# A change to a kernel

A Trainium2 kernel in raw Bass. Each change is traced through the code before it is run; then its result is given, and at the end why.

## The inputs

From the reference program:

~~~python
D_MODEL = 2048
BATCH = 1
SEQ = 256
DEPTH = 2
MEM_TOKENS = 256
EPS = 1e-6
ROPE_THETA = 10000.0
Q_BLOCK = 128
MLA_HEADS = D_MODEL // 256
QK_NOPE_DIM = 128
QK_ROPE_DIM = 64
QK_HEAD_DIM = QK_NOPE_DIM + QK_ROPE_DIM
V_HEAD_DIM = 128
Q_LORA_RANK = D_MODEL // 4
KV_LORA_RANK = D_MODEL // 8
MLA_WIDTH = MLA_HEADS * V_HEAD_DIM
CONV_WIDTH = D_MODEL // 4
CONV_K = 3
MEM_HEADS = 4
MEM_HEAD_DIM = D_MODEL // 16
MEM_WIDTH = MEM_HEADS * MEM_HEAD_DIM
MIX_WIDTH = MLA_WIDTH + CONV_WIDTH + MEM_WIDTH
IN_SPLITS = (Q_LORA_RANK, KV_LORA_RANK, QK_ROPE_DIM, CONV_WIDTH, CONV_WIDTH, CONV_WIDTH, MEM_WIDTH, MIX_WIDTH)
IN_COLS = Q_LORA_RANK + KV_LORA_RANK + QK_ROPE_DIM + 3 * CONV_WIDTH + MEM_WIDTH + MIX_WIDTH
DEPTH_2 = 1
GRID_W = 64
CTX_LEN = 256
N_MIXERS = 3
N_MOD = 6
MLP_HIDDEN = 4 * D_MODEL
NORM_EPS = 1e-6
FNET_GROUPS = 8
FNET_GROUP_DIM = D_MODEL // FNET_GROUPS
HGRN_EXPAND = 128
HGRN_HEADS = D_MODEL // HGRN_EXPAND
HGRN_DK = HGRN_EXPAND
HGRN_CHUNK = 16
def setup_inputs(seed=0):
    out = dict(first_inputs(seed))
    for name, value in second_inputs(seed + 1).items():
        if name != "x":
            out[name + "_2"] = value
    return out
def setup_inputs(seed=0):
    import zlib
    import numpy as np
    out = dict(_drawn_inputs(seed))
    spreads = {}
    factors = {'q_norm_g': 8.0, 'kv_norm_g': 8.0, 'mem_norm_g': 8.0, 'b_mod_2': 6.4, 'norm_g_2': 4.31}
    for name, (base, spread) in spreads.items():
        noise = np.random.default_rng([zlib.crc32(name.encode()), seed]).standard_normal(out[name].shape)
        drawn = base * np.exp(spread * noise) if base else spread * noise
        out[name] = __import__('jax').numpy.asarray(drawn.astype(out[name].dtype))
    for name, factor in factors.items():
        out[name] = (out[name] * factor).astype(out[name].dtype)
    return out
~~~

## The kernel

This version passes the check below. Parts that the changes do not touch are left out, as marked.

~~~python
from contextlib import ExitStack
import concourse.bass as bass
from concourse import mybir
F32 = mybir.dt.float32
F32R = mybir.dt.float32r
I32 = mybir.dt.int32
BF16 = mybir.dt.bfloat16
ALU = mybir.AluOpType
ACT = mybir.ActivationFunctionType
AX_X = mybir.AxisListType.X
P = 128
D = 2048
SEQ = 256
MT = SEQ // P
KT = D // P
DEPTH = 2
HEADS, NOPE, ROPE, VD = 8, 128, 64, 128
# ... lines 18 to 33 left out
UNITW = 2048
RAW = 4
HIR = 4
AHEAD = 3
GROUPS = (
# ... lines 39 to 45 left out
UNIT_AT = [sum(g[3] for g in GROUPS[:i]) for i in range(NG + 1)]
LU = UNIT_AT[-1]
LH = 2 * LU
H_AT = [2 * u for u in UNIT_AT]
G_OF = {name: i for i, name in reversed(list(enumerate(g[0] for g in GROUPS)))}
# ... lines 51 to 65 left out
def dve_reads(l, g):
    return l * len(DVE_READS) + sum(r <= g for r in DVE_READS)
# ... lines 68 to 73 left out
def stage_end(step):
    return min(s + 8 for s in BY_TOKEN if step < s + 8)
# ... lines 76 to 91 stand in the diff
MOD_UNITS = 192
# ... lines 93 to 103 stand in the diff
        if s % 8:
            yield FN_H + s
# ... lines 106 to 119 left out
def mod_plan():
    units, sums, free = {}, {}, -1
    for step in mod_slots():
# ... lines 123 to 125 left out
        if len(units) in MOD_LAST:
# ... lines 127 to 129 left out
            sums[free] = MOD_LAST.index(len(units))
    return units, sums
# ... lines 132 to 140 stand in the diff
TURN_PARTS = (6.28125, 0.001934051513671875, 1.255422830581665e-06, 2.430840251310684e-10)
def half_of(step):
# ... lines 143 to 146 left out
def build_program(nc, x, memt, positions, small, w_in, w_uq, w_ukv, w_mk, w_mv, w_o, post_g,
# ... lines 148 to 150 left out
    with ctx:
        origin = nc.sbuf_base + (-nc.sbuf_base) % 64
        def at(name, shape, kb, dt=F32):
            return nc.alloc_sbuf_tensor_at(name, shape, dt, offset=origin + int(kb * 1024))
        def sem(name):
            return ctx.enter_context(nc.semaphore(name))
# ... lines 157 to 159 left out
        raw = [at(f"raw{i}", [P, UNITW], 64 + 8 * i) for i in range(RAW)]
        wlo = [at(f"wlo{i}", [P, UNITW], 64 + 8 * i, F32R) for i in range(RAW)]
        whi = [at(f"whi{i}", [P, UNITW // 2], 96 + 4 * i, F32R) for i in range(HIR)]
        X = at("X", [P, MT, D], 112)
        A = 128
# ... lines 165 to 178 left out
        otok = at("otok", [P, MT, D], A + 12)
# ... lines 180 to 198 left out
        memx = at("memx", [P, KT, SEQ], 48)
        msq = at("msq", [P, KT, SEQ], 32)
        memh = at("memh", [P, 8, SEQ], A + 28, F32R)
        meml = at("meml", [P, 8, SEQ], A + 36, F32R)
# ... lines 203 to 206 left out
        rowb = at("rowb", [P, D], A + 52)
        cross = at("cross", [P, CT, SEQ], A + 4)
        xhalf = [at(f"xhalf{i}", [P, 2, SEQ], 60 + 2 * i) for i in range(2)]
        pre = at("pre", [P, CT, SEQ], A + 28)
# ... lines 211 to 216 stand in the diff
        early = [at(f"early{i}", [P, 4, 1024], kb, F32R) for i, kb in enumerate((0, 32, 0))]
        m = A + 77
        ident = at("ident", [P, P], m)
# ... lines 220 to 226 stand in the diff
        A1 = at("A1", [P, KT], m + 1.5625)
        S1 = at("S1", [P, KT], m + 1.625)
# ... lines 229 to 231 left out
        sc = at("sc", [P, 96], m + 1.96875)
# ... lines 233 to 235 left out
        OM, OR = 46, 48
# ... lines 237 to 240 left out
        banks = ctx.enter_context(nc.psum_tensor("banks", [P, 8, 512], F32))
        flat_banks = banks.rearrange("p b n -> p (b n)")
        acc = [flat_banks[:, 1024 * i:1024 * (i + 1)] for i in range(2)]
        M = [banks[:, 4 + i, :] for i in range(4)]
        pair = [flat_banks[:, 1024 * i:1024 * (i + 1)] for i in range(4)]
        MODCOL = 480
# ... lines 247 to 256 stand in the diff
        ones_set, pow_set = sem("ones_set"), sem("pow_set")
        rope_step, ang_ready, sin_ready, c_exp, cv_step = map(sem, ("rope_step", "ang_ready", "sin_ready", "c_exp", "cv_step"))
        sq_step, pool_step = sem("sq_step"), sem("pool_step")
        mem_sq, mem_add, mem_sum, mem_ss, mem_rstd, mem_rot, mem_T, mem_row, mem_hi, mem_lo = map(sem, (
            "mem_sq", "mem_add", "mem_sum", "mem_ss", "mem_rstd", "mem_rot", "mem_T", "mem_row", "mem_hi", "mem_lo"))
        x_ss, x_rstd, x_xn, x_T, x_hi, x_lo = map(sem, ("x_ss", "x_rstd", "x_xn", "x_T", "x_hi", "x_lo"))
# ... lines 263 to 265 left out
        kpe_T, swap_in, rope_prod, rope_out, conv_step = map(sem, ("kpe_T", "swap_in", "rope_prod", "rope_out", "conv_step"))
# ... lines 267 to 271 left out
        mod_used, mod_T, mod_out = map(sem, ("mod_used", "mod_T", "mod_out"))
        r_ready, r_T, rows_ready, rows_out = map(sem, ("r_ready", "r_T", "rows_ready", "rows_out"))
        row_in = [sem(f"row_in{i}") for i in range(2)]
        token_done, row_out, x_part = map(sem, ("token_done", "row_out", "x_part"))
        csx_ready, ab_ps, ab_out, ab_val, f_ps, f_pq, f_mix, f_hi, f_lo = map(sem, (
            "csx_ready", "ab_ps", "ab_out", "ab_val", "f_ps", "f_pq", "f_mix", "f_hi", "f_lo"))
# ... lines 278 to 284 stand in the diff
            return ap.rearrange("p h n -> p (h n)")
        def load_unit(sp, u, dst, src):
            if u >= RAW:
                sp.wait_ge(half_used, 2 * (u - RAW) + 2)
# ... lines 289 to 295 stand in the diff
            return raw[u % RAW][:, 0:nk * n].rearrange("p (k n) -> p k n", k=nk)
        def hi_part(step, n):
            for i, s in enumerate(BY_TOKEN):
# ... lines 299 to 301 left out
        def split_hi(act, step):
            u, n = step // 2, half_of(step)
            arrived, n_in = loaded(step)
            act.wait_ge(arrived, n_in)
            if step >= HIR:
                act.wait_ge(half_used, free_after(step))
            nc.scalar.activation(hi_part(step, n), raw[u % RAW][:, (step % 2) * n:(step % 2) * n + n],
                                 ACT.Copy).then_inc(hi_ready, 1)
        def split_lo(dve, step):
            u, n = step // 2, half_of(step)
            dve.wait_ge(hi_ready, step + 1)
            part = slice((step % 2) * n, (step % 2) * n + n)
            nc.vector.tensor_tensor(wlo[u % RAW][:, part], raw[u % RAW][:, part],
                                    hi_part(step, n).bitcast(F32), ALU.subtract).then_inc(lo_ready, 1)
        def mm(o, a, b, start, stop):
            return nc.tensor.matmul(o, a, b, start=start, stop=stop, skip_group_check=True)
        def halves(step, width, nk):
            n = nk * width
            hi = hi_part(step, n).rearrange("p (k n) -> p k n", n=width)
            lo = wlo[step // 2 % RAW][:, (step % 2) * n:(step % 2) * n + n].rearrange("p (k n) -> p k n", n=width)
            return hi, lo
        def fm_half(step, ps, act_in, cols, k0, nk, first, last, width, only=None):
            hi, lo = halves(step, width, nk)
            ah, al = act_in
            for kk in only or range(nk):
                k = k0 + kk
                for t, col in enumerate(cols):
                    o = ps[:, t * SEQ:(t + 1) * SEQ]
                    mm(o, col(hi[:, kk, :]), ah[:, k, :], first and kk == 0 and t % 2 == 0, False)
                    mm(o, col(hi[:, kk, :]), al[:, k, :], False, False)
                    w = mm(o, col(lo[:, kk, :]), ah[:, k, :], False, last and kk == nk - 1)
            return w
        def tm_half(step, ps, act_in, k0, nk, first, last, width, tokens=range(MT)):
            hi, lo = halves(step, width, nk)
# ... lines 336 to 347 left out
        def fp_half(step, ps, k0, nk, first, last):
            hi, lo = halves(step, 256, nk)
# ... lines 350 to 356 left out
        def pair_half(step, b0, k0, nk, first, last):
            hi, lo = halves(step, 512, nk)
# ... lines 359 to 365 left out
        def ukv_half(step, ps, k, first, last):
            hi, lo = halves(step, 512, 1)
# ... lines 368 to 381 left out
        four = [lambda w, t=t: w[:, t * P:(t + 1) * P] for t in range(4)]
# ... lines 383 to 390 left out
        def _(sp):
            mem_w = (w_mk, w_mv)
            def load_mods(step):
                for s in (step, step + 1):
                    if s in MOD_AT:
                        j = MOD_AT[s]
                        if j >= MRING:
                            sp.wait_ge(mod_used, j - MRING + 1)
                        col, groups, j0 = MOD_PASS[pass_of(j)]
                        n, k = P // groups, (j - j0) * (P // groups)
                        sp.dma_start(modw[j % MRING][:, :], w_mod[k:k + n, col:col + 1024 * groups].rearrange(
                            "n (e c) -> n e c", e=groups)).then_inc(mod_in[j % MRING], 16)
            def load_mem(b):
# ... lines 404 to 413 stand in the diff
                       "gate": (w_in[l], C_GATE), "wo": (w_o[l], 0)}
                for g, (name, kind, width, units, nk) in enumerate(GROUPS):
                    for i in range(units):
# ... lines 417 to 423 stand in the diff
                            if l == 0 and i == 3:
                                sp.dma_start(ident[:, :], consts).then_inc(ident_in, 16)
                                sp.dma_start(cv[:, 0:KT], cvec).then_inc(c_in, 16)
                                sp.dma_start(ropev[:, :], rope_c).then_inc(rope_in, 16)
# ... lines 428 to 435 stand in the diff
                                load_mem(b)
                        else:
                            w, c0 = src[name]
                            if name == "gate":
                                of = g - G_OF[name]
# ... lines 441 to 465 left out
            for q in range(4):
                for n in range(8):
                    for i in range(4):
                        u = ML_H // 2 + 32 * q + 4 * n + i
# ... lines 470 to 480 stand in the diff
            nc.gpsimd.memset(sc[:, POW:POW + 2], -0.5).then_inc(pow_set, 1)
            nc.gpsimd.memset(sc[:, EPSC:EPSC + 2], EPS).then_inc(pow_set, 1)
            nc.gpsimd.memset(sc[:, PS:PS + 16], EPS).then_inc(pow_set, 1)
            nc.gpsimd.memset(sc[:, XP:XP + 8], EPS).then_inc(pow_set, 1)
# ... lines 485 to 512 left out
        def _(act):
# ... lines 514 to 524 left out
            def x_squares(stage, t):
                for c in range(2):
                    act.wait_ge(x_new, 2 + 4 * stage + 2 * t + c + 1)
                    nc.scalar.activation(junk[:, 1024 * c:1024 * (c + 1)], X[:, t, 1024 * c:1024 * (c + 1)], ACT.Square, scale=D ** -0.5,
                                         accum_out=sc[:, XP + XN * t + c:XP + XN * t + c + 1]).then_inc(x_part, 1)
                act.wait_ge(x_part, 4 * stage + 2 * t + 2)
            def token_end(stage, t):
                if t == 0:
                    act.wait_ge(token_done, stage + 1)
                else:
# ... lines 535 to 541 stand in the diff
                    act.wait_ge(half_used, l * LH + 4 * (f // 4 - 2) + 3 + f % 4 // 2)
                nc.scalar.activation(memh[:, f % 8, :], mem_tile(l, f), ACT.Copy,
                                     scale=gs[:, KT + f:KT + f + 1]).then_inc(mem_hi, 1)
            act.dma_start(gs[:, :], small[0]).then_inc(small_in, 16)
            act.wait_ge(ones_set, 1)
# ... lines 547 to 560 stand in the diff
                act.dma_start(scratch[i * KT:(i + 1) * KT, :], rows[i][:, :]).then_inc(rows_out, 16)
            def spread_row(i):
                part = scratch[i * KT:(i + 1) * KT, :]
                act.wait_ge(rows_out, 16 * i + 16)
                act.dma_start(rowb[:, :], part.rearrange("k p -> (k p)").partition_broadcast(P)).then_inc(row_in[i], 16)
            def rotary_hi(l, i):
                act.wait_ge(rope_out, l * 5 + i + 1)
                if i == 0:
                    nc.scalar.activation(krh[:, :], kr[:, :], ACT.Copy).then_inc(rope_hi, 1)
                else:
                    nc.scalar.activation(qr[0:64, 2 * i - 2, :], qpe[0:64, i - 1, :], ACT.Copy)
                    nc.scalar.activation(qr[64:128, 2 * i - 1, :], qpe[64:128, i - 1, :], ACT.Copy).then_inc(rope_hi, 1)
            def ended(act, l, g):
# ... lines 574 to 587 left out
                if g in PAIRED:
# ... lines 589 to 591 left out
                        act.wait_ge(conv_out, 2 * l + i + 1)
# ... lines 593 to 611 stand in the diff
                    act.sem_inc(acc_act, 1)
            def latent_normed(l, w):
                act.wait_ge(lat[w]["rstd"], l + 1)
                a = acc[acc_of(G_OF["qlat"] + w)]
# ... lines 616 to 625 left out
            def latent_hi(l, w, nt):
                hi = (qlh, kvh)[w]
                for k in range(nt):
# ... lines 629 to 631 left out
                    nc.scalar.activation(hi[:, k, :], latent_tile(w, k), ACT.Copy, scale=gs[:, 2 * KT + r:2 * KT + r + 1]).then_inc(lat[w]["hi"], 1)
            for l in range(DEPTH):
                base = l * LH
                for s in range(LH):
                    if base + s + AHEAD < stage_end(base + s):
# ... lines 637 to 650 stand in the diff
                        if s == MEM_AT[f]:
                            round_mem(l, f)
                    if l == 0 and s in MSQ_AT:
                        b = MSQ_AT.index(s)
                        four_tiles = slice(4 * b, 4 * b + 4)
                        act.wait_ge(mem_in[b], 16)
                        nc.scalar.activation(flat(msq[:, four_tiles, :]), flat(memx[:, four_tiles, :]), ACT.Square).then_inc(mem_sq, 1)
                    if l == 0 and s == MROW_AT + 1:
# ... lines 659 to 667 stand in the diff
                            if t == MT - 1:
# ... lines 669 to 787 left out
            def whole_squares(j):
                act.wait_ge(acc_dve, DVE1 + 12 + j + 1)
                row_squares([otok[:, t, j * 512:(j + 1) * 512] for t in range(MT)], j)
            for q in range(4):
                base = ML_H + 64 * q
                for s in range(64):
# ... lines 794 to 800 left out
                    if s in (8, 16, 24, 32):
                        j = s // 8 - 1
                        act.wait_ge(half_used, base + s)
                        nc.scalar.activation(cross[:, :, :], banks[:, 4 * (j % 2):4 * (j % 2) + 4, SEQ:], ACT.Copy).then_inc(m_cross, 1)
                        act.wait_ge(m_sq, 4 * q + j + 1)
                        nc.scalar.activation(Yhi[:, 4 * j:4 * j + 4, :], sqr[:, :, :], ACT.Copy).then_inc(m_hi, 1)
                    if q == 2 and s == 40:
                        act.wait_ge(r_T, 2)
                        nc.scalar.activation(rows[1][:, :], M[3][0:KT, 0:P], ACT.Copy).then_inc(rows_ready, 1)
# ... lines 810 to 817 stand in the diff
        @block.vector
        def _(dve):
            def tt(o, a, b, op):
                return nc.vector.tensor_tensor(o, a, b, op)
# ... lines 822 to 835 left out
            def mem_rest(l, f):
                dve.wait_ge(mem_hi, l * KT + f + 1)
                nc.vector.scalar_tensor_tensor(meml[:, f % 8, :], mem_tile(l, f), gs[:, KT + f:KT + f + 1],
                                               memh[:, f % 8, :].bitcast(F32), ALU.mult, ALU.subtract).then_inc(mem_lo, 1)
# ... lines 840 to 864 left out
            def mod_unit(at_step):
                j = MOD_AT[at_step]
                c = pass_of(j)
                _, groups, j0 = MOD_PASS[c]
# ... lines 869 to 881 left out
            def mod_added(at_step):
                if at_step - 1 in MOD_SUM:
                    c = MOD_SUM[at_step - 1]
                    col, groups, _ = MOD_PASS[c]
                    dve.wait_ge(mod_T, c + 1)
                    cols = modT[:, col // P:col // P + 8 * groups].rearrange("p (e t) -> p e t", e=groups)
                    tt(cols, M[3][:, MODCOL:MODCOL + 8 * groups].rearrange("p (t e) -> p e t", e=groups), cols, ALU.add).then_inc(mod_out, 1)
# ... lines 889 to 903 stand in the diff
                scaled_rows(acc[acc_of(G_OF["wo"] + i)], post, i, 2 * (4 * l + i)).then_inc(acc_dve, 1)
            def gate_ended(l, i, part_of):
                g = G_OF["gate"] + i
                two = gate[:, i % 2 * 2:i % 2 * 2 + 2, :]
                part = GATE_PART[i // 2]
                own = slice(4 * part, 4 * part + 4)
                n = l * 4 + i // 2 + 1
                if part_of == 0:
                    if i >= 2:
                        dve.wait_ge(y_lo, l * 4 + i // 2)
                    tt(two, halves_of(g), xhalf[acc_of(g)][:, :, :], ALU.add).then_inc(acc_dve, 1)
                if part_of == 1:
                    dve.wait_ge(g_tanh, 8 * l + i + 1)
                    nc.vector.scalar_tensor_tensor(two, xhalf[acc_of(g)][:, :, :], 1.0, two, ALU.add, ALU.mult).then_inc(x_sum, 1)
                if part_of == 2 and i % 2:
                    dve.wait_ge(x_sum, 8 * l + i + 1)
                    dve.wait_ge(o_out, l * NH + sum(q + PV_LAG <= H_AT[g + 1] for q in QK_AT))
                    nc.vector.scalar_tensor_tensor(flat(gate[:, :, :]), flat(gate[:, :, :]), 0.5, flat(O[:, own, :]),
                                                   ALU.mult, ALU.mult).then_inc(y_val, 1)
                if part_of == 3 and i % 2:
                    dve.wait_ge(y_hi, n)
                    tt(Ylo[:, own, :], gate[:, :, :], Yhi[:, own, :].bitcast(F32), ALU.subtract).then_inc(y_lo, 1)
            def halves_of(g):
                return acc[acc_of(g)].rearrange("p (t e n) -> p t e n", t=2, e=2)[:, :, 0, :]
            def rotary_lo(l, i):
                dve.wait_ge(rope_hi, l * 5 + i + 1)
                if i == 0:
                    w = tt(krl[:, :], kr[:, :], krh[:, :].bitcast(F32), ALU.subtract)
                else:
                    tt(qr[64:128, 2 * i - 2, :], qpe[0:64, i - 1, :], qr[0:64, 2 * i - 2, :].bitcast(F32), ALU.subtract)
                    w = tt(qr[0:64, 2 * i - 1, :], qpe[64:128, i - 1, :], qr[64:128, 2 * i - 1, :].bitcast(F32), ALU.subtract)
                w.then_inc(rope_lo, 1)
            def ended(l, g):
                name = GROUPS[g][0]
                a = acc[acc_of(g)]
                i = g - G_OF[name]
                if name == "ukv" and i == 0:
                    rotary_lo(l, 4)
# ... lines 942 to 954 stand in the diff
                    half = xhalf[acc_of(g)]
                    own = O[:, HEADS + 2 * (i % 2):HEADS + 2 * (i % 2) + 2, :]
                if name == "gc":
                    tt(own, halves_of(g), half[:, :, :], ALU.add).then_inc(acc_dve, 1)
                    dve.wait_ge(acc_dve, dve_reads(l, g))
# ... lines 960 to 980 left out
            def latent_rest(l, w, nt):
                lo, hi = ((qll, qlh), (kvl, kvh))[w]
# ... lines 983 to 989 left out
            def rotary_keys(l):
# ... lines 991 to 994 left out
                tt(kr[:, :], kr[:, :], swap[:, :], ALU.add).then_inc(rope_out, 1)
                dve.wait_ge(rope_out, 5 * l + 1)
            for l in range(DEPTH):
# ... lines 998 to 1003 stand in the diff
                        ended(l - 1, NG - 1)
                        dve.wait_ge(acc_act, act_reads(l - 1, NG - 1))
                        row_sums().then_inc(o_ms, 1)
# ... lines 1007 to 1020 stand in the diff
                        nc.vector.reciprocal(cv[:, 2 * KT:], cv[:, KT:2 * KT]).then_inc(cv_step, 1)
                        dve.wait_ge(cv_step, 2)
                        tt(cv[:, 2 * KT:], cv[:, 2 * KT:], cv[:, 0:KT], ALU.mult).then_inc(cv_step, 1)
                        dve.wait_ge(ident_in, 16)
# ... lines 1025 to 1030 left out
                    for h in range(NH):
# ... lines 1032 to 1040 left out
                        if s == QK_AT[h] + 1:
                            dve.wait_ge(exp_ready, n)
                            nc.vector.reciprocal(sc[:, RINV + 2 * b:RINV + 2 * b + 2], sc[:, RSUM + 2 * b:RSUM + 2 * b + 2]).then_inc(inv_ready, 1)
                    for f in MEM_AT:
                        if s == MEM_AT[f]:
                            mem_rest(l, f)
# ... lines 1047 to 1059 stand in the diff
                                tt(flat(msq[:, 0:half, :]), flat(msq[:, 0:half, :]), flat(msq[:, half:2 * half, :]), ALU.add).then_inc(mem_add, 1)
                    if l == 0 and s == MSUM_AT:
                        dve.wait_ge(mem_sum, 1)
                        nc.vector.tensor_scalar(sc[:, SS:SS + 2], M[0][:, 0:2], 1.0 / D, None, ALU.mult).then_inc(mem_ss, 1)
                    if l == 0 and s == MROW_AT - 1:
                        dve.wait_ge(mem_rstd, 1)
                        dve.wait_ge(ident_in, 16)
                        for t in range(MT):
                            w = nc.vector.tensor_scalar(mrot[:, t, :], ident[:, :], 0.0, sc[:, RS + t:RS + t + 1], ALU.mult, ALU.add)
                        w.then_inc(mem_rot, 1)
                    if s == MK_END:
                        dve.wait_ge(half_used, base + s)
                        dve.wait_ge(mem_row, 1)
# ... lines 1073 to 1079 stand in the diff
                        for f in (2 * (s - X_T_AT[l]), 2 * (s - X_T_AT[l]) + 1):
                            dve.wait_ge(x_hi, l * KT + f + 1)
                            nc.vector.scalar_tensor_tensor(Hlo[:, f, :], M[f % 4][:, 0:SEQ], gs[:, f:f + 1],
                                                           Hhi[:, f, :].bitcast(F32), ALU.mult, ALU.subtract).then_inc(x_lo, 1)
# ... lines 1084 to 1102 left out
                    if l == DEPTH - 1 and s == GATE_ROW[0]:
                        dve.wait_ge(mod_out, 2)
                        tt(R[:, 0:KT], mod(2), ng(1), ALU.mult).then_inc(r_ready, 1)
                        nc.vector.scalar_tensor_tensor(A1[:, :], mod(1), 1.0, ng(0), ALU.add, ALU.mult)
# ... lines 1107 to 1113 stand in the diff
            for t in range(MT):
                token_residual(0, t, acc[acc_of(NG - 1)], post)
                token_norm(0, t)
                nc.vector.tensor_scalar(csx[:, t, :], cs[:, t, :], sc[:, RS + 2 + t:RS + 3 + t], None, ALU.mult).then_inc(csx_ready, 1)
            dve.wait_ge(row_out, 2)
# ... lines 1119 to 1168 left out
            def final_gain(j):
                if j == 0:
                    dve.wait_ge(row_in[1], 16)
                dve.wait_ge(acc_dve, DVE1 + 12 + j + 1)
                for t in range(MT):
                    c = slice(j * 512, (j + 1) * 512)
                    w = tt(fin[:, t, c], otok[:, t, c], rowb[:, c], ALU.mult)
                w.then_inc(fin_step, 1)
            for q in range(4):
                base = ML_H + 64 * q
                for s in range(65 if q < 3 else 64):
                    if s < 64:
                        mod_added(base + s)
                    if s < 64 and base + s + AHEAD < END_H:
                        split_lo(dve, base + s + AHEAD)
                    if q == 0 and s + AHEAD < KT // 2:
                        x2_rest(s + AHEAD)
                    if s < 64:
                        mod_step(base + s)
# ... lines 1188 to 1195 stand in the diff
                        dve.wait_ge(m_cross, n)
                        tt(pre[:, :, :], banks[:, 4 * (j % 2):4 * (j % 2) + 4, 0:SEQ], cross[:, :, :], ALU.add).then_inc(m_pre, 1)
                        dve.wait_ge(m_pre, n)
                        nc.vector.scalar_tensor_tensor(flat(sqr[:, :, :]), flat(pre[:, :, :]), 0.0, flat(pre[:, :, :]),
# ... lines 1200 to 1203 left out
                    if s in (40, 48, 56, 64):
# ... lines 1205 to 1208 left out
                        if q == 0:
                            nc.vector.tensor_copy(part, mine).then_inc(acc_dve, 1)
                        else:
                            dve.wait_ge(acc_dve, DVE1 + 4 * q)
# ... lines 1213 to 1236 stand in the diff
                if n:
                    pe.wait_ge(mod_out, n)
# ... lines 1239 to 1247 left out
            for l in range(DEPTH):
                base = l * LH
                for s in range(LH if l + 1 < DEPTH else LH - 8):
                    if l == 0 and s == MSUM_AT:
                        pe.wait_ge(mem_add, 5)
# ... lines 1253 to 1259 stand in the diff
                            for j in range(groups):
                                i = mm(M[2][:, c0 + j:c0 + groups * KT:groups], alike[:, (e0 + j) * P:(e0 + j + 1) * P],
# ... lines 1262 to 1353 left out
                    name, kind, width, units, nk = GROUPS[g]
                    first, last = s == H_AT[g], s == H_AT[g + 1] - 1
# ... lines 1356 to 1358 left out
                    if name == "mem":
                        j, v = s // 4, s // 2 % 2
                        if l and s in (0, 2):
# ... lines 1362 to 1374 stand in the diff
                        if v:
                            w = tm_half(step, acc[1], (memh, meml), k0 % 8, n, k0 == 0, k0 + n == KT, width)
                        else:
                            w = fm_half(step, acc[0], (memh, meml), four, k0 % 8, n, k0 == 0, k0 + n == KT, width)
                        w.then_inc(half_used, 1)
# ... lines 1380 to 1521 left out
def kernel(**inputs):
# ... lines 1523 to 1532 left out
    half = ROPE // 2
# ... lines 1534 to 1557 left out
~~~

## The check

Each version is built for the chip and then run in the instruction-level simulator with its race detector on. The run must end, and the outputs must be finite and agree with the reference within bounds. A version can fail by a data race, a semaphore race, a deadlock, NaN or inf, wrong values, a read of memory that it has not written, or a refusal by the build. The simulator fills memory that was never written with NaN and refuses most reads of bytes that still belong to an earlier tile.

## Change 1, to the kernel above

~~~diff
--- before.py
+++ after.py
@@ -76,16 +76,18 @@
 GATE_PART = (2, 0, 1, 3)
 QK_AT = [59 + 3 * h for h in range(HEADS)] + [84 + 3 * h for h in range(MH)]
 NH = HEADS + MH
+WARM = 20
 PT_LAG, PV_LAG = 4, 6
 NORM_LAG, T_LAG, HI_LAG, KPE_LAG = 2, 4, 5, 6
 C_CONV = 2 * KT + QLT + KVT
 G_CONST = C_CONV + 3 * CT + 10
-X_SQ_AT = (6, 2)
-X_N_AT = (9, 5)
-X_T_AT = (11, 9)
+X_SQ_AT = ((7, 10), (2, 3))
+X_N_AT = ((12, 13), (5, 6))
+X_T_AT = (14, 9)
 LAT_AT = (H_AT[G_OF["qlat"] + 1], H_AT[G_OF["kvlat"] + 1])
-MSQ_AT = (0, 1, 2, 3)
-MSUM_AT, MROW_AT = 5, 8
+MSQ_AT = (2, 3, 6, 9)
+MADD_AT = (3, 7, 10)
+MSUM_AT, MROW_AT = 11, 13
 MEM_AT = {f: 4 * (f // 4 - 1) + f % 4 // 2 for f in range(4, KT)}
 MEM_HEAD = {f: LH - 10 + 2 * f for f in range(4)}
 MOD_PASS = ((0, 4, 0), (2 * D, 2, 64), (3 * D, 4, 96), (5 * D, 2, 160))
@@ -93,11 +95,14 @@
 MRING = 3
 MOD_LEAD = 4
 M3_BUSY = {q + PV_LAG for q in QK_AT}
-HEAVY = ({21, 24, 26, 28, 30, 31, 32, 33, 39, 40, 41, 42, 44, 46, 48, 49, 51, 52, 54, 55, 56, 63} | set(range(64, 69)) | {72, 77, 84, 91, 98, 119, 126, 133}
+HEAVY = ({21, 24, 26, 28, 30, 31, 32, 33, 39, 40, 41, 42, 44, 45, 46, 48, 49, 51, 52, 54, 55, 56, 63} | set(range(64, 69)) | {72, 77, 84, 91, 98, 119, 126, 133}
          | {e + i for e in (88, 96, 104, 112) for i in range(2)} | {120, 128, 136})
+HEAVY_FIRST = {18}
 def mod_slots():
     for l in range(DEPTH):
         for s in range(LH):
+            if l == 0 and s in HEAVY_FIRST:
+                continue
             if (18 <= s < 139 and s not in HEAVY or l and s in (3, 6, 7)) and l * LH + s < BY_TOKEN[0] - 3:
                 yield l * LH + s
     for s in range(1, 22):
@@ -132,9 +137,11 @@
 MOD_AT, MOD_SUM = mod_plan()
 assert len(MOD_AT) == MOD_UNITS and len(MOD_SUM) == len(MOD_PASS)
 MOD_END = {c: step for step, c in MOD_SUM.items()}
-CV_AT = 6
+CV_AT = (6, 11, 12, 13)
+ANG_AT = (6, 12, 15)
 GATE_ROW = (114, 116, 118, 121)
 assert MOD_END[1] < LH + GATE_ROW[0] and MOD_END[2] < BY_TOKEN[1]
+LAST = (slice(0, D // 2), slice(D // 2, 3 * D // 4), slice(3 * D // 4, D))
 PI = 3.1415925
 INV_TURN = 0.15915494309189535
 ROUNDER = 12582912.0
@@ -211,6 +218,7 @@
         sqr = at("sqr", [P, CT, SEQ], A + 32)
         vtmp = at("vtmp", [P, 4, SEQ], A + 36)
         fin = at("fin", [P, MT, D], A + 36)
+        warm = at("warm", [P, SEQ], A + 54, F32R)
         modw = [at(f"modw{i}", [P, 1024], A + 61 + 4 * i) for i in range(MRING)]
         modacc = at("modacc", [P, 1024], A + 73)
         cs = at("cs", [P, MT, 2 * SEQ], A + 32)
@@ -220,7 +228,7 @@
         ones = at("ones", [P, 8], m + 0.5)
         sel = at("sel", [P, 8], m + 0.53125)
         gs = at("gs", [P, G_CONST], m + 0.5625)
-        alike = at("alike", [P, 6 * P], 32)
+        alike = at("alike", [P, 6 * P], A + 50)
         modT = at("modT", [P, NMOD * KT], m + 0.8125)
         ngs = at("ngs", [P, 4 * KT], m + 1.1875)
         R = at("R", [P, 2 * KT], m + 1.4375)
@@ -247,10 +255,12 @@
         def bank(g):
             return banks[:, g, :]
         raw_in = [sem(f"raw_in{i}") for i in range(RAW)]
-        first_in = sem("first_in")
+        tile_in = [sem(f"tile_in{i}") for i in range(3)]
+        second_in, warm_set = sem("second_in"), sem("warm_set")
         hi_ready, lo_ready, half_used = sem("hi_ready"), sem("lo_ready"), sem("half_used")
         acc_act, acc_dve = sem("acc_act"), sem("acc_dve")
-        ident_in, x_in, small_in, post_in = map(sem, ("ident_in", "x_in", "small_in", "post_in"))
+        ident_in, small_in, post_in = map(sem, ("ident_in", "small_in", "post_in"))
+        x_in = [sem(f"x_in{i}") for i in range(MT)]
         mem_in = [sem(f"mem_in{i}") for i in range(4)]
         memr_in = [sem(f"memr_in{i}") for i in range(2)]
         vec_in, rope_in, c_in, dft_in = map(sem, ("vec_in", "rope_in", "c_in", "dft_in"))
@@ -278,7 +288,8 @@
         x2_xn, x2_T, x2_val, x2_hi, x2_lo = map(sem, ("x2_xn", "x2_T", "x2_val", "x2_hi", "x2_lo"))
         x_copied, x_sum, conv_in, conv_out = map(sem, ("x_copied", "x_sum", "conv_in", "conv_out"))
         sel_set, cv_T, cv_ready = sem("sel_set"), sem("cv_T"), sem("cv_ready")
-        first_hi, first_lo, mem_first = sem("first_hi"), sem("first_lo"), sem("mem_first")
+        first_hi, first_lo = sem("first_hi"), sem("first_lo")
+        mem_first = [sem(f"mem_first{i}") for i in range(3)]
         m_cross, m_pre, m_sq, m_hi, m_lo = map(sem, ("m_cross", "m_pre", "m_sq", "m_hi", "m_lo"))
         fin_step, stored = sem("fin_step"), sem("stored")
         def flat(ap):
@@ -289,7 +300,11 @@
             sp.dma_start(dst, src).then_inc(raw_in[u % RAW], 16)
         def loaded(step):
             u = step // 2
-            return (first_in, 16) if step == 0 else (raw_in[u % RAW], 16 * (u // RAW + 1))
+            return (second_in, 16) if step == 2 else (raw_in[u % RAW], 16 * (u // RAW + 1))
+        def tile_loaded(k):
+            return (raw_in[0] if k == 3 else tile_in[k], 16)
+        def first_part(sems, k):
+            return (sems[1], k // 2 + 1) if k % 2 else (sems[0], k // 2 + 1)
         def weight_rows(w, k0, nk, c0, n):
             return w[k0 * P:(k0 + nk) * P, c0:c0 + n].rearrange("(k p) n -> p k n", p=P)
         def slot(u, nk, n):
@@ -404,10 +419,12 @@
                 sp.dma_start(memr[:, b % 2, :, :], memt[4 * b:4 * b + 4].rearrange("k p n -> p k n")).then_inc(memr_in[b % 2], 16)
             def load_memx(b):
                 sp.dma_start(memx[:, 4 * b:4 * b + 4, :], memt[4 * b:4 * b + 4].rearrange("k p n -> p k n")).then_inc(mem_in[b], 16)
+            for k in range(4):
+                sp.dma_start(memx[:, k, :], memt[k]).then_inc(mem_in[0] if k == 3 else mem_first[k], 16)
+                sp.dma_start(raw[0][:, 512 * k:512 * (k + 1)], w_mk[0][k * P:(k + 1) * P, 0:512]).then_inc(tile_loaded(k)[0], 16)
             for i in range(2):
-                sp.dma_start(memx[:, 2 * i:2 * i + 2, :], memt[2 * i:2 * i + 2].rearrange("k p n -> p k n")).then_inc((mem_first, mem_in[0])[i], 16)
-                sp.dma_start(raw[0][:, 1024 * i:1024 * (i + 1)].rearrange("p (k n) -> p k n", k=2),
-                             weight_rows(w_mk[0], 2 * i, 2, 0, 512)).then_inc((first_in, raw_in[0])[i], 16)
+                sp.dma_start(raw[1][:, 1024 * i:1024 * (i + 1)].rearrange("p (k n) -> p k n", k=2),
+                             weight_rows(w_mv[0], 2 * i, 2, 0, 512)).then_inc((second_in, raw_in[1])[i], 16)
             for l in range(DEPTH):
                 src = {"qlat": (w_in[l], C_Q), "kvlat": (w_in[l], C_KV), "gc": (w_in[l], C_GC), "uq": (w_uq[l], 0),
                        "ukv": (w_ukv[l], 0), "xin": (w_in[l], C_XIN), "gb": (w_in[l], C_GB), "qmem": (w_in[l], C_QM),
@@ -417,7 +434,7 @@
                         at_unit = UNIT_AT[g] + i
                         u = l * LU + at_unit
                         if kind == "MEM":
-                            if u:
+                            if u > 1:
                                 load_unit(sp, u, slot(u, nk, width), weight_rows(mem_w[i % 2][l], i // 2 * nk, nk, 0, width))
                             if l == 0 and 1 <= i < 4:
                                 load_memx(i)
@@ -428,8 +445,9 @@
                                 sp.dma_start(pos[:, :], positions.partition_broadcast(P)).then_inc(rope_in, 16)
                                 sp.dma_start(modT[:, :], bmod).then_inc(vec_in, 16)
                                 sp.dma_start(ngs[:, :], ng2).then_inc(vec_in, 16)
-                            if l == 0 and i == 4:
-                                sp.dma_start(X[:, :, :], x.rearrange("(t p) d -> p t d", p=P)).then_inc(x_in, 16)
+                            if l == 0 and i in (4, 5):
+                                t = i - 4
+                                sp.dma_start(X[:, t, :], x[t * P:(t + 1) * P, :]).then_inc(x_in[t], 16)
                             if l and at_unit in (2, 4):
                                 b = at_unit // 2 + 1
                                 sp.wait_ge(mem_lo, l * KT + 4 * (b - 1))
@@ -470,11 +488,11 @@
                         w = w_mlp_in[:, D * q:D * (q + 1)] if n < 4 else w_mlp_out[D * q:D * (q + 1), :]
                         load_unit(sp, u, slot(u, 4, 512), weight_rows(w, 4 * i, 4, 512 * (n % 4), 512))
                         load_mods(2 * u - MOD_LEAD)
-            for i in range(2 * MT):
+            for i in range(len(LAST) * MT):
                 sp.wait_ge(x_new, 10 + i + 1)
-                t, c = i // 2, slice(i % 2 * (D // 2), (i % 2 + 1) * (D // 2))
+                t, c = i // len(LAST), LAST[i % len(LAST)]
                 sp.dma_start(out[t * P:(t + 1) * P, c], X[:, t, c]).then_inc(stored, 16)
-            sp.wait_ge(stored, 32 * MT)
+            sp.wait_ge(stored, 16 * len(LAST) * MT)
         @block.gpsimd
         def _(pool):
             nc.gpsimd.memset(ones[:, :], 1.0).then_inc(ones_set, 1)
@@ -535,7 +553,7 @@
                     act.wait_ge(half_used, BY_TOKEN[stage] + 8)
             def round_mem(l, f):
                 if l == 0:
-                    act.wait_ge(mem_first if f < 2 else mem_in[f // 4], 16)
+                    act.wait_ge(mem_first[f] if f < 3 else mem_in[f // 4], 16)
                 else:
                     act.wait_ge(memr_in[f // 4 % 2], 16 * (f // 8 + 1))
                 if f >= 8:
@@ -547,14 +565,13 @@
             act.wait_ge(pow_set, 4)
             nc.scalar.activation(junk[:, 0:8], ones[:, :], ACT.Copy)
             act.wait_ge(small_in, 16)
-            round_mem(0, 0)
-            act.wait_ge(first_in, 16)
-            nc.scalar.activation(whi[0][:, 0:512], raw[0][:, 0:512], ACT.Copy).then_inc(first_hi, 1)
-            round_mem(0, 1)
-            nc.scalar.activation(whi[0][:, 512:1024], raw[0][:, 512:1024], ACT.Copy).then_inc(hi_ready, 1)
-            for f in range(2, 4):
-                round_mem(0, f)
-            split_hi(act, 1)
+            for k in range(4):
+                round_mem(0, k)
+                arrived, n_in = tile_loaded(k)
+                act.wait_ge(arrived, n_in)
+                done, _ = first_part((first_hi, hi_ready), k)
+                nc.scalar.activation(whi[k // 2][:, 512 * (k % 2):512 * (k % 2) + 512], raw[0][:, 512 * k:512 * (k + 1)],
+                                     ACT.Copy).then_inc(done, 1)
             split_hi(act, 2)
             def write_row(i):
                 act.wait_ge(rows_ready, i + 1)
@@ -593,19 +610,20 @@
                     nc.scalar.activation(xhalf[acc_of(g)][:, :, :], a.rearrange("p (t e n) -> p t e n", t=2, e=2)[:, :, 1, :],
                                          ACT.Copy).then_inc(x_copied, 1)
                 if name == "uq":
-                    rotary_hi(l, i)
+                    act.wait_ge(rope_out, l * 5 + i + 1)
                     for b in range(4):
                         w = nc.scalar.activation(swap[32 * b:32 * b + 32, :], a[32 * (b ^ 1):32 * (b ^ 1) + 32, 512:768], ACT.Copy)
                     w.then_inc(swap_in, 1)
                     nc.scalar.activation(flat(O[:, 2 * i:2 * i + 2, :]), a[:, 0:512], ACT.Copy).then_inc(acc_act, 1)
+                    rotary_hi(l, i)
                 if name == "ukv":
-                    if i == 0:
-                        rotary_hi(l, 4)
                     nc.scalar.activation(V[:, :, 256 * i:256 * i + 256],
                                          a[:, 512:1024].rearrange("p (t n) -> p t n", t=MT), ACT.Copy)
                     if i == 3:
                         act.wait_ge(rope_out, l * 5 + 5)
                     nc.scalar.activation(flat(kn[:, 2 * i:2 * i + 2, :]), a[:, 0:512], ACT.Copy).then_inc(acc_act, 1)
+                    if i == 0:
+                        rotary_hi(l, 4)
                 if name == "wo":
                     row_squares([a[:, t * 512:(t + 1) * 512] for t in range(MT)], i)
                     act.wait_ge(row_sq, 2 * (4 * l + i) + 2)
@@ -637,14 +655,14 @@
                         split_hi(act, base + s + AHEAD)
                     if l and s == 0:
                         ended(act, l - 1, NG - 1)
-                    if l == 0 and s == 20:
+                    if l == 0 and s == ANG_AT[1]:
                         act.wait_ge(ang_ready, 1)
                         nc.scalar.activation(sinT[:, :], ang[:, 0, :], ACT.Sin).then_inc(sin_ready, 1)
                         nc.scalar.activation(cosT[:, :], ang[:, 1, :], ACT.Sin).then_inc(sin_ready, 1)
-                    if l == 0 and s == CV_AT:
+                    if l == 0 and s == CV_AT[0]:
                         act.wait_ge(c_in, 16)
                         nc.scalar.activation(cv[:, KT:2 * KT], cv[:, 0:KT], ACT.Exp, scale=-1.0).then_inc(c_exp, 1)
-                    if l == 0 and s == CV_AT + 3:
+                    if l == 0 and s == CV_AT[3]:
                         act.wait_ge(cv_T, 1)
                         nc.scalar.activation(cvx[:, :], M[2][:, 0:96], ACT.Copy).then_inc(cv_ready, 1)
                     for f in MEM_AT:
@@ -659,9 +677,9 @@
                         act.wait_ge(mem_T, 1)
                         nc.scalar.activation(mrow[:, :], M[1][:, 0:SEQ], ACT.Copy).then_inc(mem_row, 1)
                     for t in range(MT):
-                        if s == X_SQ_AT[l] + t:
+                        if s == X_SQ_AT[l][t]:
                             if l == 0:
-                                act.wait_ge(x_in, 16)
+                                act.wait_ge(x_in[t], 16)
                             else:
                                 act.wait_ge(x_new, 2 * l - 1 + t)
                             square(t, 2 * l + t + 1)
@@ -810,8 +828,8 @@
                         write_row(1)
                     if q == 2 and s == 43:
                         spread_row(1)
-                    if q == 3 and s in (41, 49, 57):
-                        whole_squares(s // 8 - 5)
+                    if q == 3 and s in (41, 49, 61):
+                        whole_squares((s - 41) // 8)
             for t in range(MT):
                 act.wait_ge(row_out, 4 + t + 1)
                 row_square(otok[:, t, 1536:], 3, t)
@@ -889,15 +907,14 @@
             def mod_step(at_step):
                 if at_step in MOD_AT:
                     mod_unit(at_step)
-            mem_rest(0, 0)
-            dve.wait_ge(first_hi, 1)
-            tt(wlo[0][:, 0:512], raw[0][:, 0:512], whi[0][:, 0:512].bitcast(F32), ALU.subtract).then_inc(first_lo, 1)
-            mem_rest(0, 1)
-            dve.wait_ge(hi_ready, 1)
-            tt(wlo[0][:, 512:1024], raw[0][:, 512:1024], whi[0][:, 512:1024].bitcast(F32), ALU.subtract).then_inc(lo_ready, 1)
-            mem_rest(0, 2)
-            mem_rest(0, 3)
-            split_lo(dve, 1)
+            nc.vector.memset(warm[:, :].bitcast(F32), 1.0).then_inc(warm_set, 1)
+            for k in range(4):
+                mem_rest(0, k)
+                made, n_made = first_part((first_hi, hi_ready), k)
+                dve.wait_ge(made, n_made)
+                done, _ = first_part((first_lo, lo_ready), k)
+                c = slice(512 * (k % 2), 512 * (k % 2) + 512)
+                tt(wlo[0][:, 512 * k:512 * (k + 1)], raw[0][:, 512 * k:512 * (k + 1)], whi[k // 2][:, c].bitcast(F32), ALU.subtract).then_inc(done, 1)
             split_lo(dve, 2)
             def wo_ended(l, i):
                 dve.wait_ge(post_in, 16 * l + 16)
@@ -942,13 +959,13 @@
                 if g in DVE_READS and name != "mem":
                     dve.wait_ge(half_used, l * LH + H_AT[g + 1])
                 if name == "uq":
-                    rotary_lo(l, i)
                     dve.wait_ge(swap_in, 5 * l + i + 2)
                     o = qpe[:, i, :]
                     tt(o, a[:, 512:768], cosT[:, :], ALU.mult).then_inc(acc_dve, 1)
                     tt(swap[:, :], swap[:, :], sinT[:, :], ALU.mult).then_inc(rope_prod, 1)
                     dve.wait_ge(rope_prod, 5 * l + i + 2)
                     tt(o, o, swap[:, :], ALU.add).then_inc(rope_out, 1)
+                    rotary_lo(l, i)
                     dve.wait_ge(rope_out, 5 * l + i + 2)
                 if g in PAIRED:
                     dve.wait_ge(x_copied, paired(l, g))
@@ -998,6 +1015,8 @@
                 base = l * LH
                 for s in range(LH):
                     mod_added(base + s)
+                    if s == H_AT[G_OF["wo"]] + 3:
+                        gate_ended(l, 7, 3)
                     if base + s + AHEAD < stage_end(base + s):
                         split_lo(dve, base + s + AHEAD)
                     if l and s == 0:
@@ -1007,14 +1026,14 @@
                         dve.wait_ge(o_rstd, l)
                         dve.wait_ge(acc_dve, dve_reads(l - 1, NG - 1))
                         residual(l - 1)
-                    if l == 0 and s == 18:
+                    if l == 0 and s == ANG_AT[0]:
                         angles()
-                    if l == 0 and s == 21:
+                    if l == 0 and s == ANG_AT[2]:
                         dve.wait_ge(sin_ready, 2)
                         step(nc.vector.tensor_scalar(sinT[:, :], sinT[:, :], ropev[:, 1:2], None, ALU.mult), n_rope + 1)
                         step(tt(cosT[:, :], cosT[:, :], cosT[:, :], ALU.mult), n_rope + 2)
                         step(nc.vector.tensor_scalar(cosT[:, :], cosT[:, :], -2.0, 1.0, ALU.mult, ALU.add), n_rope + 3)
-                    if l == 0 and s == CV_AT + 1:
+                    if l == 0 and s == CV_AT[1]:
                         dve.wait_ge(c_exp, 1)
                         nc.vector.tensor_scalar(cv[:, KT:2 * KT], cv[:, KT:2 * KT], 1.0, None, ALU.add).then_inc(cv_step, 1)
                         dve.wait_ge(cv_step, 1)
@@ -1047,13 +1066,12 @@
                     for f in MEM_HEAD:
                         if s == MEM_HEAD[f] and l + 1 < DEPTH:
                             mem_rest(l + 1, f)
-                    if l == 0 and s in MSQ_AT:
-                        i = MSQ_AT.index(s)
-                        if i:
-                            dve.wait_ge(mem_sq, i + 1)
-                            if i > 1:
-                                dve.wait_ge(mem_add, i - 1)
-                            tt(flat(msq[:, 0:4, :]), flat(msq[:, 0:4, :]), flat(msq[:, 4 * i:4 * i + 4, :]), ALU.add).then_inc(mem_add, 1)
+                    if l == 0 and s in MADD_AT:
+                        i = MADD_AT.index(s) + 1
+                        dve.wait_ge(mem_sq, i + 1)
+                        if i > 1:
+                            dve.wait_ge(mem_add, i - 1)
+                        tt(flat(msq[:, 0:4, :]), flat(msq[:, 0:4, :]), flat(msq[:, 4 * i:4 * i + 4, :]), ALU.add).then_inc(mem_add, 1)
                         if i == 3:
                             for n, half in ((3, 2), (4, 1)):
                                 dve.wait_ge(mem_add, n)
@@ -1073,7 +1091,7 @@
                         tt(mkT[:, :, :], acc[0].rearrange("p (t n) -> p t n", n=SEQ),
                            mrow[:, :].unsqueeze(1).broadcast_to([P, MH, SEQ]), ALU.mult).then_inc(acc_dve, 1)
                     for t in range(MT):
-                        if s == X_N_AT[l] + t:
+                        if s == X_N_AT[l][t]:
                             dve.wait_ge(x_rstd, l + 1)
                             nc.vector.tensor_scalar(xn[:, t, :], X[:, t, :], sc[:, RS + 2 + t:RS + 3 + t], None, ALU.mult).then_inc(x_xn, 1)
                     if X_T_AT[l] <= s < X_T_AT[l] + KT // 2:
@@ -1107,7 +1125,7 @@
                         nc.vector.tensor_scalar(S1[:, :], mod(0), float(SEQ), None, ALU.mult)
                     for i in range(8):
                         part_of = s - H_AT[G_OF["gate"] + i + 1]
-                        if 1 <= part_of < 4:
+                        if 1 <= part_of < (3 if i == 7 else 4):
                             gate_ended(l, i, part_of)
             dve.wait_ge(acc_dve, DVE0 - 1)
             dve.wait_ge(dft_in, 16)
@@ -1188,8 +1206,8 @@
                     if q == 2 and s == 2:
                         dve.wait_ge(mod_out, 4)
                         tt(R[:, KT:], mod(5), ng(3), ALU.mult).then_inc(r_ready, 1)
-                    if q == 3 and s in (42, 50, 58):
-                        final_gain(s // 8 - 5)
+                    if q == 3 and s in (42, 50, 61):
+                        final_gain((s - 42) // 8 if s < 61 else 2)
                     if s in (8, 16, 24, 32):
                         j = s // 8 - 1
                         n = 4 * q + j + 1
@@ -1213,24 +1231,42 @@
                             tt(part, mine, part, ALU.add).then_inc(acc_dve, 1)
             dve.wait_ge(acc_dve, DVE1 + 12)
             dve.wait_ge(fin_step, 3)
-            c = slice(3 * 512, D)
+            last = slice(3 * 512, D)
             for t in range(MT):
                 if t == 0:
                     dve.wait_ge(token_done, 3)
                 else:
                     dve.wait_ge(half_used, END_H)
-                tt(otok[:, t, c], pair[3][:, t * 512:(t + 1) * 512], otok[:, t, c], ALU.add).then_inc(row_out, 1)
+                tt(otok[:, t, last], pair[3][:, t * 512:(t + 1) * 512], otok[:, t, last], ALU.add).then_inc(row_out, 1)
                 dve.wait_ge(row_out, 4 + t + 1)
-                tt(fin[:, t, c], otok[:, t, c], rowb[:, c], ALU.mult).then_inc(fin_step, 1)
+                tt(fin[:, t, last], otok[:, t, last], rowb[:, last], ALU.mult).then_inc(fin_step, 1)
                 dve.wait_ge(row_sq, 2 * (4 * DEPTH + 4 + 3) + t + 1)
                 nc.vector.tensor_reduce(sc[:, OM + t:OM + t + 1], sc[:, PS + PN * t:PS + PN * t + PN], AX_X, ALU.add).then_inc(o_ms, 1)
                 dve.wait_ge(fin_step, 3 + t + 1)
                 dve.wait_ge(o_rstd, DEPTH - 1 + 4 + t + 1)
-                for half in (slice(0, D // 2), slice(D // 2, D)):
-                    nc.vector.scalar_tensor_tensor(X[:, t, half], fin[:, t, half], sc[:, OR + t:OR + t + 1], X[:, t, half],
+                for c in LAST:
+                    nc.vector.scalar_tensor_tensor(X[:, t, c], fin[:, t, c], sc[:, OR + t:OR + t + 1], X[:, t, c],
                                                    ALU.mult, ALU.add).then_inc(x_new, 1)
         @block.tensor
         def _(pe):
+            def first_tile(k):
+                hi, lo = halves(k // 2, 512, 2)
+                made, n_made = first_part((first_hi, hi_ready), k)
+                pe.wait_ge(mem_hi, k + 1)
+                pe.wait_ge(made, n_made)
+                for t, col in enumerate(four):
+                    mm(acc[0][:, t * SEQ:(t + 1) * SEQ], col(hi[:, k % 2, :]), memh[:, k, :], k == 0 and t % 2 == 0, False)
+                pe.wait_ge(mem_lo, k + 1)
+                for t, col in enumerate(four):
+                    mm(acc[0][:, t * SEQ:(t + 1) * SEQ], col(hi[:, k % 2, :]), meml[:, k, :], False, False)
+                made, n_made = first_part((first_lo, lo_ready), k)
+                pe.wait_ge(made, n_made)
+                for t, col in enumerate(four):
+                    w = mm(acc[0][:, t * SEQ:(t + 1) * SEQ], col(lo[:, k % 2, :]), memh[:, k, :], False, False)
+                return w
+            pe.wait_ge(warm_set, 1)
+            for _ in range(WARM):
+                mm(M[3][:, 0:SEQ], warm[:, 0:P], warm[:, :], True, True)
             pe.wait_ge(ones_set, 1)
             def sums_read(at_step):
                 n = sum(t < at_step for t in MOD_SUM)
@@ -1253,7 +1289,7 @@
                         for t in range(MT):
                             i = mm(M[0][:, t:t + 1], msq[:, 0, t * P:(t + 1) * P], ones[:, 0:1], True, True)
                         i.then_inc(mem_sum, 1)
-                    if l == 0 and s == CV_AT + 2:
+                    if l == 0 and s == CV_AT[2]:
                         pe.wait_ge(cv_step, 3)
                         pe.wait_ge(sel_set, 1)
                         for c0, e0, groups in ((0, 0, 4), (64, 4, 2)):
@@ -1362,13 +1398,9 @@
                             pe.wait_ge(acc_act, act_reads(l - 1, NG - 2 + v))
                             pe.wait_ge(acc_dve, dve_reads(l - 1, NG - 2 + v))
                         k0 = 4 * j + s % 2 * n
-                        if step == 0:
-                            pe.wait_ge(mem_lo, 1)
-                            pe.wait_ge(first_lo, 1)
-                            fm_half(step, acc[0], (memh, meml), four, 0, n, True, False, width, [0])
-                            pe.wait_ge(mem_lo, 2)
-                            pe.wait_ge(lo_ready, 1)
-                            fm_half(step, acc[0], (memh, meml), four, 0, n, False, False, width, [1]).then_inc(half_used, 1)
+                        if step < 2:
+                            first_tile(2 * step)
+                            first_tile(2 * step + 1).then_inc(half_used, 1)
                             continue
                         pe.wait_ge(mem_lo, l * KT + k0 + n)
                         pe.wait_ge(lo_ready, step + 1)
~~~

### Trace

1. Inventory, in diff order.
 - Schedule constants: X squares, norms and transposes, memory squares and sums, `CV_AT`, `ANG_AT`, mod slots, `LAST`.
 - New `warm` at A+54; `alike` moves from 32 to A+50.
 - New semaphores: `tile_in`, `second_in`, `warm_set`, lists `x_in` and `mem_first`.
 - SP: unit 0 comes in four tiles, unit 1 in two halves, X in two tokens, the output in six stores.
 - ACT and DVE: four-tile prologue, rotary work moved later, squares/angles/cv moved, `gate_ended(l, 7, 3)` hoisted, last gain at s=61.
 - PE: 20 warm matmuls into M[3], `first_tile`, `CV_AT[2]`.

2. Unit 0. For k=0..3, SP writes `memx[:, k, :]` and 512 columns of `raw[0]`. The semaphores are `mem_first[0..2]` then `mem_in[0]`, and `tile_in[0..2]` then `raw_in[0]`. ACT calls `round_mem(0, k)`, which waits on `mem_first[f] if f < 3 else mem_in[f // 4]`, then on `tile_loaded(k)`. Each semaphore has one DMA in flight. The next `raw_in[0]` load is u=4, behind `half_used` >= 2, so its value 32 cannot mix with the first 16.

3. Hi/lo counts. `first_part` gives k=0: first 1; k=1: ready 1; k=2: first 2; k=3: ready 2. ACT writes `whi[0]` for k=0,1 and `whi[1]` for k=2,3, at columns 0 and 512. Then `split_hi(act, 2)` brings `hi_ready` to 3. DVE writes `wlo[0]` over `raw[0]` only after the matching hi wait, so ACT has finished reading. `lo_ready` is 1, 2, then 3 after `split_lo(dve, 2)`, which agrees with `lo_ready, step + 1`. The removed step-1 splits are replaced by k=2,3.

4. Is step 2 covered? `loaded(2)` returns `(second_in, 16)`, the first 1024 columns of `raw[1]`; `loaded(3)` returns `(raw_in[1], 16)`, the rest. SP skips both units through `if u > 1`, and `w_mv` rows 0..511 match unit 1. The next `raw_in[1]` load, u=5, waits for `half_used` >= 4. No semaphore race.

5. `first_tile`. k=0 starts at t=0 and t=2, the first matmul in each of `acc[0]`'s two banks. The PSUM page of the Trainium skill says that start clears the bits of the whole 2 KiB bank, so t=1 and t=3 find clear bits and overwrite. Later passes add. All three products of each k are issued. Tiles 1 and 3 increment `half_used`, giving 1 and 2; step 1 no longer reaches the generic path because of `continue`.

6. `warm`. DVE writes 256 ones per partition and increments `warm_set`; PE waits for 1. Operands are `[128,128]` and `[128,256]`, and the output is 1 KiB of bank 7. Every warm matmul starts and nothing reads the result. A+54..55 lies inside `rowb` (A+52..60), written only by the late `spread_row`, after PE has moved far past. The F32R tile is written through an F32 view; 1.0 is exact. Whether the builder objects to that view is not settled by the skill. Other tiles at that place are declared in lines left out.

7. `msq`. ACT squares at 2, 3, 6, 9; DVE adds at 3, 7, 10, waiting for `mem_sq` 2, 3, 4. At s=10 the two tree adds bring `mem_add` to 5, and PE at 11 waits for 5. Tiles 0..2 of block 0 are safe because ACT waited for `mem_first` in its prologue. `alike` at 32 would now overlap live `msq`; moving it to A+50..53 removes that. Only `rowb`, late, is printed over it.

8. cv: Exp at 6, DVE at 11, PE at 12, ACT copy of M[2] at 13. The first mod slot is 19, since 18 is skipped. Mod slots: 18..138 holds 121, less 47 heavy ones, leaving 74; layer 0 has 73. Unit 96 therefore falls early in layer 1, before `LH + 114`. Three slots vanish in all, and the asserts guard the plan; its tail is left out.

9. X. SP loads token 0 after u=4 (`half_used` >= 2) and token 1 after u=5 (>= 4). ACT squares at 7 and 10 wait for `x_in[t]`, and DVE normalises at 12 and 13. Tiles f=0,1 are split at s=14 and the projection starts after the 16 memory steps; f=14,15 come at 21, ahead of step 23 if each half takes two tiles. No cycle.

10. Are the M banks free at 14? M[0] is read by DVE at 11, before its norms. M[2] is read by ACT at 13 and M[1] by ACT at 14 (`mem_row`), while f=1 uses M[1] at 14 and f=2 uses M[2] at 15. DVE's norm at 13 follows `hi_ready` 17, made at the start of ACT's iteration 13, so `x_xn` alone no longer proves `mem_row`; with the old 8/9 against 11 it did. A wait for `mem_row` or an equal one before the transposes would be in PE lines 1262-1353, left out. This stays the open risk.

11. Rotary. ACT's uq path now waits for `rope_out` i+1, fills `swap`, copies O, then runs `rotary_hi(l, i)`. DVE waits for `swap_in`, rotates, increments `rope_out`, then runs `rotary_lo(l, i)`, which waits for `rope_hi`. ACT's `rope_hi` needs only `rope_out` i+1, made by DVE one group earlier. For ukv, `rotary_hi(l, 4)` needs `rope_out` 5, already made by uq 3. `swap` is rewritten only after `rope_out` shows the previous product read. No cycle.

12. Angles: DVE at 6, ACT at 12, DVE at 15; positions load at unit 3. Homes of `ang`, `sinT` and `cosT` are left out.

13. `gate_ended(l, 7, 3)` runs at wo+3 before `split_lo`. It waits for `y_hi`, which follows `y_val` from DVE's iteration wo+2, and the loop's `(3 if i == 7 else 4)` prevents a second call. ACT's split at wo+3 needs PE steps already supplied. No cycle shows.

14. Tail. `(41-41)//8, (49-41)//8, (61-41)//8` give 0, 1, 2; DVE's gain gives 0, 1, 2 at 42, 50, 61. Column 2 is accumulated at 56, before both. DVE raises `x_new` 6 times, 11..16; SP waits for 11..16, and `stored` reaches 96 = 16*3*2.

15. Weighing. Every printed count, wait and region closes. The riskiest new access is the f=1 transpose into M[1] beside ACT's `mem_row` copy; a data race is the likeliest fault if PE does not wait there. The printed reader lines alone do not establish that failure. For the new prologue, `if step < 2` with its four waits per tile closes the access. The forecast is a pass, with that bank reuse as its main doubt.

Verdict before the run: it passes the check (chance of passing: 60 in 100).

### Result

The version passed the check. It also gave the right result on a Trainium2 chip.

## Why change 1 passed

A near version failed with a data race:

~~~text
PsumBankConflict: PSUM bank conflict (core 0): DVE READ(banks) and the earlier Activation READ(banks) both use PSUM bank 1, partitions 0-31, and nothing orders them: the earlier instruction is Activation instruction #119 and engine DVE is only synchronized with Activation instructions through #117.
Prior Instruction I-1483 : ACT Activation out=[dt.float32@swap_84_set+8192:[[256, 32], [1, 256]]] in=[dt.float32@banks_set+512:[[4096, 32], [1, 256]], 0, 1, 0] func=ActivationFunctionType.Copy 
[cut]
~~~

From that version to this one:

~~~diff
--- before.py
+++ after.py
@@ -960,10 +960,9 @@
                     dve.wait_ge(half_used, l * LH + H_AT[g + 1])
                 if name == "uq":
+                    dve.wait_ge(swap_in, 5 * l + i + 2)
                     o = qpe[:, i, :]
                     tt(o, a[:, 512:768], cosT[:, :], ALU.mult).then_inc(acc_dve, 1)
-                    dve.wait_ge(swap_in, 5 * l + i + 2)
                     tt(swap[:, :], swap[:, :], sinT[:, :], ALU.mult).then_inc(rope_prod, 1)
                     dve.wait_ge(rope_prod, 5 * l + i + 2)
-                    dve.wait_ge(acc_dve, dve_reads(l, g))
                     tt(o, o, swap[:, :], ALU.add).then_inc(rope_out, 1)
                     rotary_lo(l, i)
~~~

The place that could most easily have broken is the uq block, where two engines read one PSUM bank. ACT fills `swap` with four copies from `a[32 * (b ^ 1):32 * (b ^ 1) + 32, 512:768]`. DVE multiplies the same columns in `tt(o, a[:, 512:768], cosT[:, :], ALU.mult)`. Columns 512 to 767 of `acc[0]` lie in bank 1.

In this version `dve.wait_ge(swap_in, 5 * l + i + 2)` stands before that multiply. `swap_in` is raised by the last of the four copies. ACT's queue is strict FIFO, so all four reads are over. ACT's following copy of `a[:, 0:512]` uses the other bank.

The near version waited only after the multiply. The message names the pair's ACT side: the copy from `banks_set+512` into `swap_84_set+8192`, that is b=1, reading partitions 0-31. Its other side is a DVE read of bank 1, synchronized only through #117; that this is the cosine multiply is likely.

The rule comes from the PSUM page and the message: two engines on one bank and quadrant collide, reads against reads included. The kernel before the change had the wait in this place too.

Dropping the `acc_dve` wait is covered: the `swap` product stands between the write and the read of `o`, and its `rope_prod` is awaited.

The trace in hindsight. The forecast was right. Step 11 decided it only in part: it states the order "DVE waits for `swap_in`, rotates" and closes cycles and the rewriting of `swap`, but does not test the two engines' reads of bank 1, which the near version shows to be the real risk. One sentence of step 7 is false: `rowb` is not the only printed tile over `alike`, since `fin` takes 16 KiB from A+36 and so covers A+50..52; its printed writes are late too, so nothing broke.

The simulator pass settles step 10's doubt about M[1] and `mem_row`, and step 6's about the builder and the F32 view, for the simulator; the chip run gave the right result. Steps 8, 9, 10, 12 and 13 rested partly on left-out lines: the plan's tail, tiles per half step, the transposes, the homes of `ang`, `sinT` and `cosT`, and ACT's `y_hi`.

To carry over. When waits and helper calls are reordered around a PSUM accumulator that ScalarE and VectorE both read, check that a wait for the first reader's last instruction stands before the second reader's first access to that bank and quadrant, even if both only read.
